# A change to a kernel

A Trainium2 kernel in raw Bass. Each change is traced through the code before it is run; then its result is given, and at the end why.

## The inputs

From the reference program:

~~~python
D_MODEL = 1024
BATCH = 1
SEQ = 512
DEPTH = 2
GRID_W = 64
CTX_LEN = 256
MLA_HEADS = 8
MLA_NOPE = 64
MLA_ROPE = 32
MLA_V = 64
MLA_QK = MLA_NOPE + MLA_ROPE
MLA_WIDTH = MLA_HEADS * MLA_V
Q_RANK = 256
KV_RANK = 128
SC_WIDTH = 256
SC_K = 3
CF_WIDTH = 256
CF_K = 31
D_MIX = MLA_WIDTH + SC_WIDTH + CF_WIDTH
IN_SPLITS = (Q_RANK, KV_RANK, MLA_ROPE, MLA_WIDTH, SC_WIDTH, SC_WIDTH, SC_WIDTH, SC_WIDTH, 2 * CF_WIDTH, CF_WIDTH)
D_IN = Q_RANK + KV_RANK + MLA_ROPE + MLA_WIDTH + 4 * SC_WIDTH + 3 * CF_WIDTH
ROPE_THETA = 10000.0
Q_BLOCK = 128
EPS = 1e-6
LN_EPS = 1e-5
DEPTH_2 = 1
HEAD_DIM = 64
N_HEADS_DIL = 8
N_HEADS_FOX = 8
D_DIL = N_HEADS_DIL * HEAD_DIM
D_FOX = N_HEADS_FOX * HEAD_DIM
D_MIX_2 = D_DIL + D_FOX
D_IN_2 = 3 * D_DIL + 3 * D_FOX + N_HEADS_FOX
DILATED_BRANCHES = ((128, 1), (512, 4), (2048, 16))
SEG = 128
BLOCK_Q = 128
N_BUCKETS = 32
MAX_DISTANCE = 2048
N_GROUPS = 4
EXPERTS_PER_GROUP = 8
N_EXPERTS = N_GROUPS * EXPERTS_PER_GROUP
D_EXPERT = 256
def setup_inputs(seed=0):
    out = dict(first_inputs(seed))
    for name, value in second_inputs(seed + 1).items():
        if name != "x":
            out[name + "_2"] = value
    return out
def setup_inputs(seed=0):
    import zlib
    import numpy as np
    out = dict(_drawn_inputs(seed))
    spreads = {}
    factors = {'q_norm_w': 8.0,
     'kv_norm_w': 5.466,
     'q_head_norm_w': 8.0,
     'k_head_norm_w': 8.0,
     'cf_conv_b': 3.1,
     'cf_ln_w': 4.962,
     'cf_ln_b': 4.354,
     'cf_pw_b': 3.43,
     'out_norm_dil_2': 4.054,
     'out_norm_fox_2': 3.52,
     'ffn_norm_2': 3.076,
     'b_router_group_2': 8.0,
     'b_router_expert_2': 8.0,
     'final_norm_2': 2.739}
    for name, (base, spread) in spreads.items():
        noise = np.random.default_rng([zlib.crc32(name.encode()), seed]).standard_normal(out[name].shape)
        drawn = base * np.exp(spread * noise) if base else spread * noise
        out[name] = __import__('jax').numpy.asarray(drawn.astype(out[name].dtype))
    for name, factor in factors.items():
        out[name] = (out[name] * factor).astype(out[name].dtype)
    return out
~~~

## The kernel

This version passes the check below. Parts that the changes do not touch are left out, as marked.

~~~python
from contextlib import ExitStack
import numpy as np
import concourse.bass as bass
from concourse import mybir
F32 = mybir.dt.float32
U32 = mybir.dt.uint32
I32 = mybir.dt.int32
ACT = mybir.ActivationFunctionType
ALU = mybir.AluOpType
AX = mybir.AxisListType.X
P = 128
D = 1024
KC = D // P
T_X, T_CTX = 512, 256
TILES = {0: 2, 1: 4, 2: 2, 3: 4, 4: 4, 5: 4}
X_AT = {0: 0, 1: 2, 2: 0, 3: 2, 4: 2, 5: 2}
# ... lines 17 to 19 left out
HEADS, NOPE, ROPE, DV = 8, 64, 32, 64
QK = NOPE + ROPE
# ... lines 22 to 30 left out
NEG = -1e30
NE, TOPK, DE = 32, 2, 256
CAP = 64
OVER = 16
NONE = 4096
LOW = -3.0e38
# ... lines 37 to 41 left out
    at, out = 0, {}
# ... lines 43 to 46 left out
ROW, NROW = row_starts(ROWS)
# ... lines 48 to 50 left out
        self.sem, self.counts = sem, counts
    def through(self, i):
        return sum(n for k, n in self.counts.items() if k <= i)
    def at(self, i, j):
        return self.through(i - 1) + j + 1
def free(ap, *dims, off=0):
    return bass.AP(ap.tensor, ap.offset + off, [list(ap.ap[0])] + [list(d) for d in dims])
# ... lines 58 to 111 left out
def build(nc, a, out):
    with ExitStack() as ctx:
        def sb(name, shape, dt=F32):
            return ctx.enter_context(nc.sbuf_tensor(name, shape, dt))
        def sem(name):
            return ctx.enter_context(nc.semaphore(name))
        def event(name, counts):
            return Event(sem(name), counts)
        X = sb("X", [P, 6, D])
        RH = sb("RH", [P, 8, 512])
        RY = sb("RY", [P, 8, 512])
        RK = sb("RK", [P, 6144])
        RM = sb("RM", [P, 10240])
        RING = sb("RING", [P, 3, 4096])
        WS = sb("WS", [P, 3072])
# ... lines 127 to 131 left out
        CST = sb("CST", [P, 6 * P + 160])
        COL = sb("COL", [P, 2, NROW])
# ... lines 134 to 139 left out
        SMALL = sb("SMALL", [P, 96])
        TOK = sb("TOK", [P, 4], U32)
        SLOT = sb("SLOT", [P, 48], U32)
        WROW = sb("WROW", [P, OVER], U32)
        WGT = sb("WGT", [P, 4, 2])
        PS = ctx.enter_context(nc.psum_tensor("PS", [P, 8, 512], F32))
        IDENT, FLIP, BEFORE, TRI, ONES = (CST[:, n * P:(n + 1) * P] for n in range(5))
        COS, SIN, IOTA = CST[:, 640:704], CST[:, 704:768], CST[:, 768:800]
        MEAN = CST[:, 800:928]
        ss, rs = SMALL[:, 0:8], SMALL[:, 8:16]
# ... lines 150 to 154 left out
        DEN = sb("DEN", [P, 2, 16])
        NMX2 = sb("NMX2", [P, 4])
        OSS = sb("OSS", [P, 8])
        HT, YT = RH, RY
        XN = RY[:, :, :].rearrange("p a b -> p (a b)").rearrange("p (t d) -> p t d", t=4)
# ... lines 160 to 164 left out
        SCP = RM[:, 6784:7812].rearrange("p (b t) -> p b t", b=2)
# ... lines 166 to 210 left out
        XCTX = X[:, 0:2, :].rearrange("p a b -> p (a b)")
        DN = [[RK[:, 4096:6144], XCTX], [WS[:, 0:2048], RM[:, 8064:10112]]]
        YP = RING[:, 0:2, :].rearrange("p a b -> p (a b)").rearrange("p (n d) -> p n d", n=8)
        XG = [RM[:, 0:1024], RM[:, 1024:2048], TMPf, WUQf[:, 0:1024]]
# ... lines 215 to 221 stand in the diff
        WR = RM[:, 7680:7680 + 8 * 36].rearrange("p (k c) -> p k c", k=8)
        XTR = [RM[:, 1024 * n:1024 * n + 1024].rearrange("p (k t) -> p k t", k=8) for n in range(4)]
        BR = RM[:, 7968:8004]
# ... lines 225 to 258 left out
        v_ch, a_ch, g_ch = sem("vector_chain"), sem("scalar_chain"), sem("gpsimd_chain")
        a_ms = event("mean_squares_ready", nt)
        g_rs = event("norm_scale_ready", nt)
# ... lines 262 to 303 left out
        p_o = event("output_projected", {0: 4, 1: 8, 3: 8, 4: 16})
# ... lines 305 to 314 left out
        g_sq, p_ss2, v_ss2, g_or, g_w2 = (sem("outputs2_squares"), sem("outputs2_square_sums"), sem("outputs2_mean_squares"),
                                          sem("outputs2_norm"), sem("out_weights2_scaled"))
# ... lines 317 to 323 stand in the diff
        d_fw = sem("final_weight_loaded")
# ... lines 325 to 332 left out
        p_la, a_la, p_fin = sem("last_places_turned"), sem("last_places_copied"), sem("last_rows_placed")
# ... lines 334 to 338 left out
        use = {k: n for n, k in enumerate(plan)}
# ... lines 340 to 390 left out
        def load_rows(engine, dst, rows, sem_, layer=None):
# ... lines 392 to 400 left out
        def _(sp):
# ... lines 402 to 412 left out
            for layer in range(2):
                for m, name in enumerate(("q_head_norm_w", "k_head_norm_w")):
                    sp.dma_start(HW[:, layer, m, :], bass.AP(a[name].tensor, layer * QK, [[0, P], [1, QK]])).then_inc(s_hw, 16)
# ... lines 416 to 419 left out
            for n in range(4, NW):
# ... lines 421 to 425 left out
                if plan[n] == ("in_feat", 0, 3):
                    sp.dma_start(X[:, 2:6, :], a["x"][0].rearrange("(t p) d -> p t d", p=P)).then_inc(s_x[1], 16)
# ... lines 428 to 436 left out
                if plan[n] == ("in2", 4, PARTS2[2]):
                    sp.wait_ge(d_rr, 16)
                    sp.wait_ge(p_o.sem, p_o.at(3, 0))
                    sp.dma_start(BD[:, :, :], bass.AP(rr_d.tensor, 1, [[1, P], [640, 8], [1, 512]])).then_inc(d_tg, 16)
# ... lines 441 to 450 stand in the diff
                if kind == "main":
# ... lines 452 to 463 left out
            sp.wait_ge(p_o.sem, p_o.through(4))
            load_gate_up(1)
            load_gate_up(2, (0,))
            sp.wait_ge(d_xn, 16 * 4)
# ... lines 468 to 474 stand in the diff
            for n in range(3, NP):
# ... lines 476 to 489 left out
            for t in range(4):
                sp.wait_ge(v_fn, t + 1)
                sp.dma_start(out[0].rearrange("(t p) d -> p t d", p=P)[:, t, :], X[:, 2 + t, :]).then_inc(d_out, 16)
            sp.wait_ge(d_out, 16 * 4)
        @block.gpsimd
        def _(g):
            chain = [0]
            def link(ins):
                chain[0] += 1
                ins.then_inc(g_ch, 1)
                g.wait_ge(g_ch, chain[0])
# ... lines 501 to 519 left out
            def rope_key(i, n, t):
# ... lines 521 to 523 left out
                dst = free(head_rows(n), [QK, HEADS], [1, ROPE], off=NOPE)
# ... lines 525 to 592 left out
            for u, s in SLOTS:
# ... lines 594 to 610 left out
                if s == 28:
                    g.wait_ge(d_wr, 16 * 5)
                    g.tensor_tensor(WR, WR, free(COLB[:, :], [1, 8], [0, 36], off=ROWB["ffn_norm_2"]), ALU.mult).then_inc(g_wr, 1)
                if s == 33:
# ... lines 615 to 620 stand in the diff
            wgr, wur, wdr = (a[f"w_expert_{s}_2"][0].rearrange("e (p k) c -> (e p) (k c)", p=P) for s in ("gate", "up", "down"))
            row_at = bass.IndirectOffsetOnAxis
            column = lambda n: TILE_PAIRS[n][1] + (0 if TILE_PAIRS[n][0] == "main" else 16)
            def gather(n):
                rows = row_at(ap=SLOT[:, column(n):column(n) + 1], axis=0)
                g.indirect_dma_start(XG[n % 4], None, xn_d, rows, bounds_check=T_X - 1, oob_is_err=False).then_inc(g_x[n % 4], 16)
            def scatter(n):
                rows = row_at(ap=SLOT[:, 24 + column(n):25 + column(n)], axis=0)
                g.indirect_dma_start(y_d, rows, YO[n % 3], None, bounds_check=TOPK * T_X - 1, oob_is_err=False).then_inc(m_st[n % 3], 16)
            def zero_last():
                for n in (NP - 2, NP - 1):
                    rows = row_at(ap=SLOT[:, 24 + column(n):25 + column(n)], axis=0)
                    g.indirect_dma_start(y_d, rows, YO[2], None, bounds_check=TOPK * T_X - 1, oob_is_err=False).then_inc(m_st[2], 16)
# ... lines 634 to 650 left out
            g.wait_ge(v_sl, 1)
# ... lines 652 to 657 stand in the diff
            over_gate_up(3)
# ... lines 659 to 671 left out
        def _(act):
            chain = [0]
            def link(ins):
                chain[0] += 1
                ins.then_inc(a_ch, 1)
                act.wait_ge(a_ch, chain[0])
# ... lines 678 to 681 left out
            act.dma_start(X[:, 0:2, :], a["ctx"][0].rearrange("(t p) d -> p t d", p=P)).then_inc(s_x[0], 16)
# ... lines 683 to 687 left out
            def columns(layer):
                act.wait_ge(p_col, layer + 2)
                A(COL[:, layer, :], PS[:, layer + 1, 0:NROW], ACT.Copy).then_inc(a_col, 1)
# ... lines 691 to 707 left out
            def hidden(i):
                T = nt[i] * P
# ... lines 710 to 714 left out
            def hidden_tile(i, t):
                act.wait_ge(p_xt.sem, p_xt.at(i, t))
                for k in range(8):
                    src, dst = PS[:, 6 + k // 4, (k % 4) * P:(k % 4 + 1) * P], HT[:, k, t * P:(t + 1) * P]
# ... lines 719 to 724 left out
            def projections(i):
                T = nt[i] * P
# ... lines 727 to 735 left out
                for t in range(nt[i]):
# ... lines 737 to 741 left out
                    A(SQ[:, 256:384], U[:, t, q:q + KV_RANK], ACT.Square, scale=KV_RANK ** -0.5,
                      accum_out=uss[:, 2 * t + 1:2 * t + 2]).then_inc(a_um.sem, 1)
# ... lines 744 to 780 left out
            def low_rank(i):
                T = nt[i] * P
                chunks = (0, 1, 2) if i in FULL else (2,)
                for n, c in enumerate(chunks):
                    act.wait_ge(p_ct.sem, p_ct.at(i, n))
                    col = ROW["q_norm_w"] + c
                    dst = YT[:, c, 0:T] if c < 2 else key_rank(i)[:, 0:T]
# ... lines 788 to 848 left out
                        act.wait_ge(p_t.sem, p_t.at(i, turn[(i, "A", q)]))
# ... lines 850 to 852 left out
            def conv_squares(i):
                T = nt[i] * P
# ... lines 855 to 858 left out
            def conv_scale(i):
                T = nt[i] * P
# ... lines 861 to 863 left out
            def conv_silu(i):
                T = nt[i] * P
# ... lines 866 to 932 left out
            for u, s in SLOTS:
                if s is not None:
                    if s >= 5 and s % 4 == 1:
# ... lines 936 to 939 left out
                        A(TMP[:, o % 2, :], PS[:, 7, :], ACT.Copy).then_inc(a_rd2, 1)
                    if 1 <= s <= 32:
# ... lines 942 to 945 left out
                        A(PT2[0][:, 0:q + 1, :], free(PS[:, 4, :], [P, q + 1], [1, P]), ACT.Copy).then_inc(a_t2, 1)
                    if s < 32:
# ... lines 948 to 951 left out
                        for z in range(2):
# ... lines 953 to 955 left out
                            A(row, row, ACT.Exp, scale=-1.0, bias=NMX2[:, n % 4:n % 4 + 1],
                              accum_out=DEN[:, o % 2, 2 * p + z:2 * p + z + 1]).then_inc(a_e2, 1)
# ... lines 958 to 961 left out
                if u is not None and u % 2 == 1:
                    copied(12 + u // 2)
            def router_rows(n):
                t = 3 - n
                act.wait_ge(p_rt, n + 1)
                A(XTR[t][:, 0:4, :], free(PS[:, 2, :], [P, 4], [1, P]), ACT.Copy).then_inc(a_rt, 1)
            def store_rows(n):
# ... lines 969 to 974 stand in the diff
            router_rows(0)
            store_rows(0)
            store_rows(1)
# ... lines 978 to 993 stand in the diff
                act.wait_ge(m_gu, n + 1)
                A(SG[n % 2], PS[:, n % 2, 0:DE], ACT.Silu).then_inc(m_sg, 1)
            def copies(n):
                act.wait_ge(m_ht, n + 1)
                A(HET[n % 2], free(PS[:, 6, :], [P, 2], [1, P]), ACT.Copy).then_inc(m_hc, 1)
            def rows(n):
# ... lines 1000 to 1002 left out
                A(YO[n % 3][:, 0:512], PS[:, 2, :], ACT.Copy).then_inc(m_ya, 1)
# ... lines 1004 to 1017 stand in the diff
                    half_tile(NP - 1)
                    A(rs[:, 0:1], epsc, ACT.Sqrt)
            for t in range(4):
                act.wait_ge(v_g, t + 1)
                A(XN[:, t, :], X[:, 2 + t, :], ACT.Square, scale=D ** -0.5, accum_out=ss[:, t:t + 1]).then_inc(a_fq, 1)
                act.wait_ge(a_fq, t + 1)
                A(ss[:, t:t + 1], ss[:, t:t + 1], ACT.Sqrt, bias=epsc).then_inc(a_fm, 1)
        @block.vector
        def _(v):
            chain = [0]
            def link(ins):
                chain[0] += 1
                ins.then_inc(v_ch, 1)
                v.wait_ge(v_ch, chain[0])
# ... lines 1032 to 1049 left out
            def norm_rows(i, only=None):
                for n in range(nt[i]) if only is None else only:
                    t = tile_order(i)[n]
                    v.wait_ge(g_rs.sem, g_rs.at(i, n))
                    src, dst = X[:, X_AT[i] + t, :], row_tile(i, t)
                    if i in (1, 3):
                        src = free(src, [512, 2], [1, 512])
                    if i == 5:
                        src, dst = free(src, [1, 8], [8, P]), free(dst, [P, 8], [1, P])
                    v.tensor_scalar(dst, src, rs[:, t:t + 1], None, ALU.mult).then_inc(v_xn.sem, 1)
            def projections(i):
                T = nt[i] * P
# ... lines 1062 to 1073 left out
                for u, c in enumerate(UNITS):
# ... lines 1075 to 1081 left out
                    if c in (4, 5, 6, 7, 10, 11):
                        v.wait_ge(a_u.sem, a_u.at(i, j))
                        dst = (SCP[:, c - 4, 1:1 + T] if c < 6 else YT[:, 4 + c - 6, 0:T] if c < 8
# ... lines 1085 to 1109 left out
            def conv_step(i, s):
                T = nt[i] * P
                L = LAYER[i]
                if s == 0:
                    v.wait_ge(v_f.sem, v_f.at(i, 1))
                for b in range(2):
# ... lines 1116 to 1119 left out
                    if s == 0:
                        bias = COL[:, L, ROW["cf_conv_b"] + b:ROW["cf_conv_b"] + b + 1]
# ... lines 1122 to 1129 left out
            def short_step(i, s):
                T = nt[i] * P
                L = LAYER[i]
# ... lines 1133 to 1156 left out
                            v.wait_ge(p_t.sem, p_t.at(i, turn[(i, "A", q - 2)]))
# ... lines 1158 to 1167 left out
                        v.wait_ge(a_t.sem, a_t.at(i, turn[(i, "A", q)]))
# ... lines 1169 to 1179 left out
            def conv_centre(i):
                T = nt[i] * P
# ... lines 1182 to 1185 left out
            def conv_norm(i):
                T = nt[i] * P
# ... lines 1188 to 1192 left out
            def conv_branch(i, m):
                T = nt[i] * P
# ... lines 1195 to 1271 left out
            for u, s in SLOTS:
# ... lines 1273 to 1308 left out
                if s == 32:
                    norm_rows(5, (0,))
# ... lines 1311 to 1314 left out
            def logits(n):
                t = 3 - n
                v.wait_ge(p_lg, n + 1)
                v.wait_ge(g_rs.sem, g_rs.at(5, n))
# ... lines 1319 to 1331 stand in the diff
            mean_square(7)
            v.tensor_copy(I64[:, 0:32], IOTA)
# ... lines 1334 to 1402 stand in the diff
            v.tensor_reduce(QUOT, free(QCMP, [7, 8], [1, 7]), AX, ALU.add)
            link(v.tensor_tensor(OV, INC, EXT, ALU.subtract))
# ... lines 1405 to 1448 stand in the diff
                    v.wait_ge(m_gu, n - 1)
# ... lines 1450 to 1459 left out
            def down_rows(n):
                v.wait_ge(m_dn, 2 * n + 2)
                if stored(n, n % 3):
# ... lines 1463 to 1469 stand in the diff
                for k in range(TOPK):
                    link(v.scalar_tensor_tensor(xt, YP[:, 2 * t + k, :], WGT[:, t, k:k + 1], xt, ALU.mult, ALU.add))
# ... lines 1472 to 1482 left out
            def last_sums(t):
                v.wait_ge(p_fin, t + 1)
                v.tensor_tensor(X[:, 2 + t, :], X[:, 2 + t, :], free(PS[:, 2 * t, :], [1, D]), ALU.add).then_inc(v_g, 1)
            def final_rows(t):
# ... lines 1487 to 1489 left out
                v.scalar_tensor_tensor(xt, xt, rs[:, t:t + 1], GB[:, :], ALU.mult, ALU.mult).then_inc(v_fn, 1)
# ... lines 1491 to 1503 left out
        def _(pe):
            mm, tr = pe.matmul, pe.transpose
# ... lines 1506 to 1557 left out
            def projections(i):
                if i in (0, 2):
                    pe.wait_ge(a_ht.sem, a_ht.through(i))
                T = nt[i] * P
                j = 0
                def bank():
                    if j >= 2:
                        pe.wait_ge(a_u.sem, a_u.at(i, j - 2))
                    elif i in (1, 3):
                        before = {1: 0, 3: 1}[i]
# ... lines 1568 to 1712 left out
            def conv_mean(i):
                T = nt[i] * P
# ... lines 1715 to 1720 left out
            def conv_variance(i):
                T = nt[i] * P
# ... lines 1723 to 1726 left out
            def pointwise(i, m):
                T = nt[i] * P
# ... lines 1729 to 1881 left out
            def inverses2(o):
# ... lines 1883 to 1885 left out
                for c in range(4):
                    last = tr(PS[:, 7, c * P:(c + 1) * P], TMP[:, o % 2, c * P:(c + 1) * P], IDENT)
                last.then_inc(p_rd2, 1)
            def square_sum2(o):
# ... lines 1890 to 1896 stand in the diff
                    pe.wait_ge(a_w, 23 + z)
                else:
                    pe.wait_ge(v_o.sem, v_o.at(4, z - 2))
                pe.wait_ge(g_w2, c + 1)
# ... lines 1901 to 1909 stand in the diff
                if s is not None and 1 <= s <= 32:
                    turn2(s - 1)
                if u is not None:
                    unit(12 + u // 2, range(4) if u % 2 == 0 else range(4, 8))
                if s in OUT_AT:
                    output2(OUT_AT[s])
                if s is not None and 1 <= s <= 32:
# ... lines 1917 to 1921 left out
            def router_turn(n, c):
# ... lines 1923 to 1925 left out
                if n >= 1:
                    pe.wait_ge((a_rt, v_rt)[c], n)
                pe.wait_ge(v_o.sem, v_o.at(4, 8 + 2 * n + (1 if n < 3 else c)))
# ... lines 1929 to 1935 stand in the diff
                    pe.wait_ge(a_t2, 32)
# ... lines 1937 to 1948 stand in the diff
            router_logits(0)
# ... lines 1950 to 1952 left out
            output2(14)
# ... lines 1954 to 1981 stand in the diff
                    pe.wait_ge(m_xc, n)
                for k in range(8):
                    last = tr(PS[:, 4 + k // 4, (k % 4) * P:(k % 4 + 1) * P], XG[n % 4][:, k * P:(k + 1) * P], IDENT)
                last.then_inc(m_xt, 1)
            def gate_up(n, ks=range(8)):
# ... lines 1987 to 1997 left out
            def turn_hidden(n):
# ... lines 1999 to 2001 left out
                for j in range(2):
                    last = tr(PS[:, 6, j * P:(j + 1) * P], HE[n % 2][:, j * P:(j + 1) * P], IDENT)
                last.then_inc(m_ht, 1)
            def down(n):
                pe.wait_ge(m_hc, n + 1)
                pe.wait_ge((o_dn if TILE_PAIRS[n][0] == "over" else w_dn)[n % 2], 32 * loads_through(n, 2))
                if n >= 1:
# ... lines 2009 to 2015 stand in the diff
                    for j in range(2):
                        for z in range(2):
                            last = mm(PS[64 * z:64 * z + 64, 2 + c, :], HET[n % 2][:, j, 64 * z:64 * z + 64],
                                      DN[n % 2][z][:, 1024 * j + 512 * c:1024 * j + 512 * c + 512], start=(j == 0), stop=(j == 1))
                    last.then_inc(m_dn, 1)
            def place(z, t, c):
                return mm(PS[:, 2 * t + c, :], LAST_T[z][:, t * P:(t + 1) * P], YO[(NP - 2 + z) % 3][:, 512 * c:512 * c + 512],
                          start=(z == 0), stop=(z == 1))
# ... lines 2024 to 2032 stand in the diff
                down(n)
# ... lines 2034 to 2055 left out
def constants():
    eye = np.eye(P, dtype=np.float32)
    before = np.triu(np.ones((P, P), np.float32), 1)
# ... lines 2059 to 2098 left out
~~~

## The check

Each version is built for the chip and then run in the instruction-level simulator with its race detector on. The run must end, and the outputs must be finite and agree with the reference within bounds. A version can fail by a data race, a semaphore race, a deadlock, NaN or inf, wrong values, a read of memory that it has not written, or a refusal by the build. The simulator fills memory that was never written with NaN and refuses most reads of bytes that still belong to an earlier tile. The race detector takes semaphore waits and drains, with what follows from them, as order. Queue order serves between TensorE's matmuls and transposes, except in the row-tile case below; on another engine it does not order a compute instruction's write after an earlier compute instruction's read, whatever the distance. It also counts as data races, when nothing orders them, two engines on one PSUM bank and 32-partition quadrant, reads included; two matmuls from different row tiles of one tiling mode into one bank and quadrant; and two Pool instructions in which different Q7 cores both read or both write the same 16 partitions, the cores being counted from each operand's start partition. A wait on an engine's compute instruction covers its earlier compute instructions. Most reads of SBUF or PSUM bytes last written under another tensor's name are refused, padding included.

## Change 1, to the kernel above

~~~diff
--- before.py
+++ after.py
@@ -215,7 +215,9 @@
         XGT = [RM[:, 2048 + 1024 * n:3072 + 1024 * n].rearrange("p (k s) -> p k s", k=8) for n in range(2)]
         YO = [RM[:, 4096:5120], RM[:, 5120:6144], WUKV[:, :]]
         LAST_T = [WPWf[:, 0:512], WUQf[:, 1024:1536]]
-        LAST, PART = [WS[:, 2048:2560], WS[:, 0:512]], WS[:, 2560:3072]
+        LAST, PART = [WS[:, 2048:2560], WS[:, 2560:3072]], RM[:, 5120:5632]
+        OHM, VTM = WS[:, 768:1280], WS[:, 1280:1792]
+        OHF, VTF = RM[:, 6144:6656], WS[:, 1792:2048]
         HE = [RM[:, 6144 + 256 * n:6400 + 256 * n] for n in range(2)]
         HET = [RM[:, 6656 + 256 * n:6912 + 256 * n].rearrange("p (j s) -> p j s", j=2) for n in range(2)]
         SG = [RM[:, 7168 + 256 * n:7424 + 256 * n] for n in range(2)]
@@ -317,7 +319,7 @@
         d_xn, d_wr = sem("normed_rows_stored"), sem("router_weights")
         p_rt, a_rt, v_rt, g_wr = (sem("router_rows_turned"), sem("router_rows_copied_scalar"), sem("router_rows_copied_vector"),
                                   sem("router_weights_scaled"))
-        a_xn, v_l = sem("last_rows_normed"), sem("router_logits_scaled")
+        a_xn, g_xn, v_l = sem("last_rows_normed"), sem("third_rows_normed"), sem("router_logits_scaled")
         p_lg, v_lg, a_lg = sem("router_logits"), sem("router_vector"), sem("router_exp")
         p_rk, v_pos, p_sl, v_sl, v_wr = (sem("ranks"), sem("slot_factors_ready"), sem("slots_summed"), sem("slots_ready"),
                                          sem("overflow_rows_ready"))
@@ -441,10 +443,10 @@
                 load_chunk(n)
             sp.wait_ge(v_mx2, 32)
             sp.dma_start(FFW, a["ffn_norm_2"][0].rearrange("(p k) -> p k", k=8)).then_inc(d_wr, 16)
-            sp.dma_start(WR[:, :, 0:4], a["w_router_group_2"][0].rearrange("(k p) c -> p k c", p=P)).then_inc(d_wr, 16)
-            sp.dma_start(WR[:, :, 4:36], a["w_router_expert_2"][0].rearrange("(k p) c -> p k c", p=P)).then_inc(d_wr, 16)
-            sp.dma_start(BR[:, 0:4], bass.AP(a["b_router_group_2"].tensor, 0, [[0, P], [1, 4]])).then_inc(d_wr, 16)
-            sp.dma_start(BR[:, 4:36], bass.AP(a["b_router_expert_2"].tensor, 0, [[0, P], [1, 32]])).then_inc(d_wr, 16)
+            sp.dma_start(WR[:, :, 32:36], a["w_router_group_2"][0].rearrange("(k p) c -> p k c", p=P)).then_inc(d_wr, 16)
+            sp.dma_start(WR[:, :, 0:32], a["w_router_expert_2"][0].rearrange("(k p) c -> p k c", p=P)).then_inc(d_wr, 16)
+            sp.dma_start(BR[:, 32:36], bass.AP(a["b_router_group_2"].tensor, 0, [[0, P], [1, 4]])).then_inc(d_wr, 16)
+            sp.dma_start(BR[:, 0:32], bass.AP(a["b_router_expert_2"].tensor, 0, [[0, P], [1, 32]])).then_inc(d_wr, 16)
             wg, wu, wd = (a[f"w_expert_{s}_2"][0].rearrange("e (p k) c -> e p (k c)", p=P) for s in ("gate", "up", "down"))
             def load_gate_up(n, experts=(0, 1)):
                 kind, m = TILE_PAIRS[n]
@@ -468,7 +470,7 @@
             load_gate_up(2, (1,))
             sp.wait_ge(p_ss2, 8)
             sp.dma_start(GB[:, :], bass.AP(a["final_norm_2"].tensor, 0, [[0, P], [1, D]])).then_inc(d_fw, 16)
-            sp.wait_ge(p_sl, 1)
+            sp.wait_ge(p_sl, 2)
             sp.wait_ge(v_wr, 2)
             sp.wait_ge(m_xt, 1)
             load_down(1)
@@ -615,6 +617,8 @@
                     row_root(5, 1)
             output_root(7)
             row_root(5, 2)
+            g.wait_ge(g_rs.sem, g_rs.at(5, 2))
+            g.tensor_scalar(free(XN[:, 1, :], [P, 8], [1, P]), free(X[:, 3, :], [1, 8], [8, P]), rs[:, 1:2], None, ALU.mult).then_inc(g_xn, 1)
             row_root(5, 3)
             g.wait_ge(p_pv2, 32)
             link(g.memset(YO[2], 0.0))
@@ -652,6 +656,7 @@
             for n in range(4):
                 gather(n)
             g.wait_ge(v_wr, 1)
+            g.wait_ge(v_sl, 2)
             g.wait_ge(m_xt, 1)
             gather(4)
             zero_last()
@@ -969,6 +974,8 @@
                 t = 3 - n
                 if n == 3:
                     act.wait_ge(a_xn, 1)
+                elif n == 2:
+                    act.wait_ge(g_xn, 1)
                 else:
                     act.wait_ge(v_xn.sem, v_xn.at(5, n))
                 act.dma_start(xn_d.rearrange("(t p) d -> p t d", p=P)[:, t, :], XN[:, t, :]).then_inc(d_xn, 16)
@@ -978,16 +985,16 @@
             row_scale(5, (2,))
             router_rows(1)
             router_rows(2)
-            store_rows(2)
             router_rows(3)
             row_scale(5, (3,))
+            store_rows(2)
             act.wait_ge(g_rs.sem, g_rs.at(5, 3))
             A(free(XN[:, 0, :], [P, 8], [1, P]), free(X[:, 2, :], [1, 8], [8, P]), ACT.Copy, scale=rs[:, 0:1]).then_inc(a_xn, 1)
             store_rows(3)
-            act.wait_ge(v_lg, 1)
+            act.wait_ge(v_lg, 5)
             for t in range(4):
                 e = RM[:, 9600 + 64 * t:9664 + 64 * t]
-                A(e[:, 0:4], RM[:, 8064 + 64 * t:8068 + 64 * t], ACT.Exp, bias=e[:, 8:9], accum_out=e[:, 9:10])
+                A(e[:, 0:4], RM[:, 8352 + 64 * t:8356 + 64 * t], ACT.Exp, bias=e[:, 8:9], accum_out=e[:, 9:10])
             every = RM[:, 9600:9856]
             A(free(every, [64, 4], off=10), free(every, [64, 4], off=11), ACT.Exp).then_inc(a_lg, 1)
             def half_tile(n):
@@ -1004,14 +1011,13 @@
                 if n == NP - 1:
                     act.wait_ge(m_dn, 2 * n + 2)
                     A(YO[n % 3][:, 512:1024], PS[:, 3, :], ACT.Copy).then_inc(m_yv, 1)
-            act.wait_ge(p_la, 1)
-            for z in range(2):
-                last = A(LAST_T[z], PS[:, 6 + z, :], ACT.Copy)
-            last.then_inc(a_la, 1)
             half_tile(0)
             for n in range(NP):
                 if n + 1 < NP - 1:
                     half_tile(n + 1)
+                if n < 2:
+                    act.wait_ge(p_la, n + 1)
+                    A(LAST_T[n], PS[:, 7, :], ACT.Copy).then_inc(a_la, 1)
                 copies(n)
                 rows(n)
                 if n == NP - 2:
@@ -1319,13 +1325,59 @@
                 v.scalar_tensor_tensor(RM[:, LOGITS + 64 * t:LOGITS + 64 * t + 36], PS[:, 4 + n % 2, 64 * t:64 * t + 36], rs[:, t:t + 1], BR,
                                        ALU.mult, ALU.add).then_inc(v_l, 1)
             TOKF, THR, UNIT, I64 = WS[:, 0:4], WS[:, 4:11], WS[:, 16:48], WS[:, 48:112]
-            VAL, VALM = WS[:, 112:128], WS[:, 128:144]
+            VAL = WS[:, 112:128]
             FAR, RANK, QUOT, REST, FIRST, OVSUM, OVAT = (WS[:, 144 + 8 * n:152 + 8 * n] for n in range(7))
             EXT, INC, OV = (WS[:, 208 + 32 * n:240 + 32 * n] for n in range(3))
-            CMP, QCMP, OHO, OHR, VT = WS[:, 320:544], WS[:, 544:600], WS[:, 608:736], WS[:, 768:1280], WS[:, 1280:2048]
+            CMP, QCMP, OHO = WS[:, 320:544], WS[:, 544:600], WS[:, 608:736]
             ENDS, ENDED = WS[:, 2048:2560], WS[:, 2560:2576]
             ROUTE, LOGITS, PICK, EXPS = 8064, 8320, 8576, 9600
             SUMS = RM[:, 8832:9088]
+            ROUTE, LOGITS, PICK, SCRATCH, EXPS = 8064, 8320, 8576, 9856, 9600
+            SUMS = RM[:, 8832:9088]
+            SCR = RM[:, 9088:9152]
+            ONEHOT = RM[:, PICK:PICK + 256]
+            PRD = RM[:, SCRATCH:SCRATCH + 256]
+            def tiles(base, *dims, off=0):
+                return free(RM[:, base:base + 256], [64, 4], *dims, off=off)
+            words = lambda t, o, n: RM[:, ROUTE + 64 * t + o:ROUTE + 64 * t + o + n]
+            def choose(n, part):
+                t = 3 - n
+                seen = RM[:, LOGITS + 64 * t:LOGITS + 64 * t + 40]
+                masked = RM[:, SCRATCH + 64 * t:SCRATCH + 64 * t + 32]
+                if part == 0:
+                    v.wait_ge(v_l, n + 1)
+                    link(v.max(words(t, 8, 8), seen[:, 32:40]))
+                    link(v.max_index(words(t, 16, 8).bitcast(U32), words(t, 8, 8), seen[:, 32:40]))
+                    link(v.tensor_copy(words(t, 24, 1), words(t, 16, 1).bitcast(U32)))
+                    link(v.tensor_scalar(words(t, 28, 4), IOTA[:, 0:4], words(t, 24, 1), 1.0, ALU.is_equal, ALU.subtract))
+                    link(v.scalar_tensor_tensor(free(masked, [8, 4], [1, 8]), free(words(t, 28, 4), [1, 4], [0, 8]), -NEG,
+                                                free(seen, [8, 4], [1, 8]), ALU.mult, ALU.add))
+                else:
+                    link(v.max(words(t, 40, 8), masked))
+                    link(v.max_index(words(t, 48, 8).bitcast(U32), words(t, 40, 8), masked))
+                    link(v.tensor_copy(words(t, 56, 2), words(t, 48, 2).bitcast(U32)))
+                    one = ONEHOT[:, 64 * t:64 * t + 64]
+                    link(v.tensor_tensor(free(one, [32, 2], [1, 32]), free(IOTA, [0, 2], [1, 32]), free(words(t, 56, 2), [1, 2], [0, 32]),
+                                         ALU.is_equal))
+                    own = SUMS[:, 32 * t:32 * t + 32]
+                    last = v.tensor_tensor(own, one[:, 0:32], one[:, 32:64], ALU.add)
+                    if n in (1, 2):
+                        link(last)
+                        before = SUMS[:, 96:128] if n == 1 else SUMS[:, 128:160]
+                        last = v.tensor_tensor(SUMS[:, 96 + 32 * n:128 + 32 * n], before, own, ALU.add)
+                    last.then_inc(v_lg, 1)
+                    for c in range(2):
+                        v.tensor_tensor(free(VTM, [64, 2], [32, 2], [1, 16], off=128 * t + 16 * c), free(one, [32, 2], [1, 2], [2, 16]),
+                                        free(VAL, [1, 2], [0, 2], [0, 16], off=8 * c + 2 * t), ALU.mult)
+            def places(n, tiles_):
+                t = 3 - n
+                w = 2 * tiles_
+                v.wait_ge(p_rk, n + 1)
+                link(v.tensor_tensor(free(PRD, [32, w], [1, 32], off=64 * t), free(ONEHOT, [32, w], [1, 32], off=64 * t),
+                                     free(PS[:, 6, :], [32, tiles_], [0, 2], [1, 32], off=32 * t), ALU.mult))
+                link(v.tensor_reduce(RANK[:, 2 * t:2 * t + w], free(PRD, [32, w], [1, 32], off=64 * t), AX, ALU.add))
+                v.tensor_tensor(free(OHM, [64, w], [1, 64], off=128 * t), free(I64, [0, w], [1, 64]),
+                                free(RANK, [1, w], [0, 64], off=2 * t), ALU.is_equal).then_inc(v_pos, 1)
             router_rows(0)
             residual2(13)
             norm_rows(5, (1,))
@@ -1334,69 +1386,39 @@
             v.tensor_scalar(I64[:, 32:64], IOTA, 32.0, None, ALU.add)
             v.tensor_scalar(THR, IOTA[:, 0:7], float(CAP), float(CAP), ALU.mult, ALU.add)
             v.memset(UNIT, 1.0)
+            v.memset(tiles(LOGITS, [1, 4], off=36), LOW)
             link(v.tensor_copy(TOKF, TOK[:, :]))
             link(v.tensor_scalar(free(VAL, [2, 4], [1, 2]), free(TOKF, [1, 4], [0, 2]), -float(NONE), None, ALU.add))
-            v.scalar_tensor_tensor(free(VAL, [2, 4], [1, 2], off=8), free(IOTA, [0, 4], [1, 2]), float(T_X), free(VAL, [2, 4], [1, 2]),
-                                   ALU.mult, ALU.add)
+            link(v.scalar_tensor_tensor(free(VAL, [2, 4], [1, 2], off=8), free(IOTA, [0, 4], [1, 2]), float(T_X), free(VAL, [2, 4], [1, 2]),
+                                        ALU.mult, ALU.add))
             router_rows(1)
             logits(0)
+            choose(0, 0)
+            choose(0, 1)
             residual2(14)
+            logits(1)
             router_rows(2)
-            logits(1)
-            norm_rows(5, (2,))
-            SCR = RM[:, 9088:9152]
-            def tiles(base, *dims, off=0, dt=None):
-                ap = RM[:, base:base + 256]
-                return free(ap if dt is None else ap.bitcast(dt), [64, 4], *dims, off=off)
-            words = lambda t, o, n: RM[:, ROUTE + 64 * t + o:ROUTE + 64 * t + o + n]
-            PRD = RM[:, 9856:10112]
-            EID = lambda *dims: tiles(ROUTE, *dims, off=56)
-            ONEHOT = RM[:, PICK:PICK + 256]
-            v.memset(tiles(ROUTE, [1, 8]), LOW)
-            v.memset(SUMS[:, 128:160], 0.0)
+            choose(1, 0)
+            choose(1, 1)
+            places(0, 1)
             residual2(15)
+            logits(2)
+            choose(2, 0)
             router_rows(3)
-            logits(2)
+            choose(2, 1)
+            places(1, 1)
             logits(3)
-            v.wait_ge(v_l, 4)
-            link(v.tensor_copy(tiles(ROUTE, [1, 4]), tiles(LOGITS, [1, 4])))
-            for t in range(4):
-                last = v.max(words(t, 8, 8), words(t, 0, 8))
-            link(last)
-            for t in range(4):
-                last = v.max_index(words(t, 16, 8).bitcast(U32), words(t, 8, 8), words(t, 0, 8))
-            link(last)
-            link(v.tensor_copy(tiles(ROUTE, [1, 8], off=24), tiles(ROUTE, [1, 8], off=16, dt=U32)))
-            group = free(SCR, [4, 4], [1, 4])
-            link(v.tensor_tensor(group, free(IOTA, [0, 4], [1, 4]), tiles(ROUTE, [0, 4], off=24), ALU.is_equal))
-            for t in range(4):
-                last = v.tensor_tensor(free(PRD, [8, 4], [1, 8], off=32 * t), free(RM[:, LOGITS:LOGITS + 256], [8, 4], [1, 8], off=64 * t + 4),
-                                       free(SCR, [1, 4], [0, 8], off=4 * t), ALU.mult)
-            link(last)
-            link(v.tensor_reduce(tiles(ROUTE, [1, 8], off=32), free(PRD, [32, 4], [1, 8], [8, 4]), AX, ALU.add))
-            for t in range(4):
-                last = v.max(words(t, 40, 8), words(t, 32, 8))
-            link(last)
-            for t in range(4):
-                last = v.max_index(words(t, 48, 8).bitcast(U32), words(t, 40, 8), words(t, 32, 8))
-            link(last)
-            link(v.tensor_copy(EID([1, 2]), tiles(ROUTE, [1, 2], off=48, dt=U32)))
-            link(v.scalar_tensor_tensor(EID([1, 2]), tiles(ROUTE, [0, 2], off=24), 8.0, EID([1, 2]), ALU.mult, ALU.add))
-            for k in range(2):
-                last = v.tensor_tensor(free(ONEHOT, [64, 4], [1, 32], off=32 * k), free(IOTA, [0, 4], [1, 32]),
-                                       tiles(ROUTE, [0, 32], off=56 + k), ALU.is_equal)
-            link(last)
-            link(v.tensor_tensor(free(SUMS, [32, 4], [1, 32]), free(ONEHOT, [64, 4], [1, 32]), free(ONEHOT, [64, 4], [1, 32], off=32), ALU.add))
-            link(v.tensor_tensor(free(SUMS, [64, 2], [1, 32], off=160), free(SUMS, [64, 2], [1, 32]), free(SUMS, [64, 2], [1, 32], off=32), ALU.add))
-            link(v.tensor_tensor(free(SUMS, [32, 2], [1, 32], off=192), free(SUMS, [0, 2], [1, 32], off=160), free(SUMS, [160, 2], [1, 32], off=64), ALU.add))
+            choose(3, 0)
+            choose(3, 1)
+            places(3, 2)
             v.tensor_scalar(tiles(EXPS, [1, 1], off=8), tiles(ROUTE, [1, 1], off=8), -1.0, None, ALU.mult)
             v.tensor_tensor(tiles(EXPS, [1, 1], off=11), tiles(ROUTE, [1, 1], off=41), tiles(ROUTE, [1, 1], off=40), ALU.subtract).then_inc(v_lg, 1)
-            v.wait_ge(p_rk, 1)
-            for k in range(2):
-                v.tensor_tensor(free(PRD, [64, 4], [1, 32], off=32 * k), free(ONEHOT, [64, 4], [1, 32], off=32 * k),
-                                free(PS[:, 1, :], [32, 4], [1, 32]), ALU.mult)
-            link(v.tensor_tensor(free(CMP, [7, 32], [1, 7]), free(PS[:, 1, :], [1, 32], [0, 7], off=128), free(THR, [0, 32], [1, 7]), ALU.is_gt))
-            v.tensor_reduce(RANK, free(PRD, [32, 8], [1, 32]), AX, ALU.add)
+            v.wait_ge(p_sl, 1)
+            v.tensor_scalar(free(SLOT[:, :], [24, 2], [1, 16]), free(PS[:, 7, :], [16, 2], [1, 16], off=256), float(NONE), None, ALU.add).then_inc(v_sl, 1)
+            v.wait_ge(v_sl, 1)
+            v.tensor_scalar(SLOT[:, 14:16], PS[:, 7, 270:272], float(NONE), float(T_X - 1), ALU.add, ALU.min)
+            v.wait_ge(p_rk, 5)
+            link(v.tensor_tensor(free(CMP, [7, 32], [1, 7]), free(PS[:, 6, :], [1, 32], [0, 7], off=128), free(THR, [0, 32], [1, 7]), ALU.is_gt))
             link(v.tensor_reduce(EXT, free(CMP, [7, 32], [1, 7]), AX, ALU.add))
             v.tensor_tensor(free(QCMP, [7, 8], [1, 7]), free(RANK, [1, 8], [0, 7]), free(THR, [0, 8], [1, 7]), ALU.is_ge)
             link(v.tensor_tensor_scan(INC, UNIT, EXT, 0.0, ALU.mult, ALU.add))
@@ -1405,44 +1427,40 @@
             v.scalar_tensor_tensor(REST, QUOT, -float(CAP), RANK, ALU.mult, ALU.add)
             v.tensor_scalar(FIRST, QUOT, 0.0, None, ALU.is_equal)
             link(v.tensor_tensor(free(PRD, [32, 8], [1, 32]), free(ONEHOT, [32, 8], [1, 32]), free(OV, [0, 8], [1, 32]), ALU.mult))
-            v.tensor_tensor(free(VALM, [8, 2], [1, 8]), free(VAL, [8, 2], [1, 8]), free(FIRST, [0, 2], [1, 8]), ALU.mult)
-            v.tensor_tensor(free(OHR, [64, 8], [1, 64]), free(I64, [0, 8], [1, 64]), free(REST, [1, 8], [0, 64]), ALU.is_equal)
+            v.tensor_tensor(free(OHF, [64, 8], [1, 64]), free(I64, [0, 8], [1, 64]), free(REST, [1, 8], [0, 64]), ALU.is_equal)
             link(v.tensor_reduce(OVSUM, free(PRD, [32, 8], [1, 32]), AX, ALU.add))
             link(v.scalar_tensor_tensor(FAR, FIRST, 100.0, OVSUM, ALU.mult, ALU.add))
             link(v.scalar_tensor_tensor(OVAT, QUOT, -1.0, FAR, ALU.add, ALU.add))
             link(v.tensor_tensor(free(OHO, [16, 8], [1, 16]), free(IOTA, [0, 8], [1, 16]), free(OVAT, [1, 8], [0, 16]), ALU.is_equal))
             for c in range(2):
-                v.tensor_tensor(free(VT, [96, 8], [48, 2], [1, 16], off=24 * c), free(ONEHOT, [32, 8], [1, 2], [2, 16]),
-                                free(VALM, [1, 8], [0, 2], [0, 16], off=8 * c), ALU.mult)
-            for c in range(2):
-                last = v.tensor_tensor(free(VT, [96, 8], [48, 2], [1, 8], off=24 * c + 16), free(OHO, [16, 8], [8, 2], [1, 8]),
+                last = v.tensor_tensor(free(VTF, [32, 8], [16, 2], [1, 8], off=8 * c), free(OHO, [16, 8], [8, 2], [1, 8]),
                                        free(VAL, [1, 8], [0, 2], [0, 8], off=8 * c), ALU.mult)
             last.then_inc(v_pos, 1)
-            link(v.tensor_tensor(free(ENDS, [32, OVER], [1, 32]), free(INC, [0, OVER], [1, 32]), free(IOTA, [1, OVER], [0, 32]), ALU.is_le))
-            link(v.tensor_reduce(ENDED, free(ENDS, [32, OVER], [1, 32]), AX, ALU.add))
-            v.scalar_tensor_tensor(WROW[:, :], ENDED, float(P), free(TOKF, [0, OVER]), ALU.mult, ALU.add).then_inc(v_wr, 1)
-            v.wait_ge(p_sl, 1)
-            v.tensor_scalar(SLOT[:, :], PS[:, 1, 256:304], float(NONE), None, ALU.add).then_inc(v_sl, 1)
-            v.wait_ge(a_lg, 1)
-            total = free(SCR, [1, 4], [1, 1], off=40)
-            link(v.tensor_scalar(total, tiles(EXPS, [1, 1], off=10), 1.0, None, ALU.add))
-            link(v.tensor_tensor(total, total, tiles(EXPS, [1, 1], off=9), ALU.mult))
-            link(v.reciprocal(WGT[:, :, 0:1], total))
-            link(v.tensor_tensor(WGT[:, :, 1:2], WGT[:, :, 0:1], tiles(EXPS, [1, 1], off=10), ALU.mult))
-            link(v.tensor_tensor(free(SCR, [4, 8], [1, 4], off=16), free(ONEHOT, [32, 8], [1, 4], off=28), free(FIRST, [1, 8], [0, 4]), ALU.mult))
-            link(v.tensor_tensor(free(SCR, [4, 8], [1, 4], off=16), free(SCR, [4, 8], [1, 4], off=16),
-                                 free(WGT[:, :, :].rearrange("p t k -> p (t k)"), [1, 8], [0, 4]), ALU.mult))
-            v.tensor_scalar(SLOT[:, 14:16], PS[:, 1, 270:272], float(NONE), float(T_X - 1), ALU.add, ALU.min)
-            for z in range(2):
-                for k, dst in enumerate((LAST[z], PART)):
-                    last = v.tensor_tensor(free(dst, [P, 4], [64, 2], [1, 64]), free(OHR, [P, 4], [0, 2], [1, 64], off=64 * k),
-                                           free(SCR, [8, 4], [1, 2], [0, 64], off=16 + 4 * k + 2 * z), ALU.mult)
-                link(last)
-                last = v.tensor_tensor(LAST[z], LAST[z], PART, ALU.add)
-                if z == 0:
+            def overflow_rows():
+                link(v.tensor_tensor(free(ENDS, [32, OVER], [1, 32]), free(INC, [0, OVER], [1, 32]), free(IOTA, [1, OVER], [0, 32]), ALU.is_le))
+                link(v.tensor_reduce(ENDED, free(ENDS, [32, OVER], [1, 32]), AX, ALU.add))
+                v.scalar_tensor_tensor(WROW[:, :], ENDED, float(P), free(TOKF, [0, OVER]), ALU.mult, ALU.add).then_inc(v_wr, 1)
+                v.wait_ge(p_sl, 2)
+                v.tensor_scalar(free(SLOT[:, :], [24, 2], [1, 8], off=16), free(PS[:, 7, :], [8, 2], [1, 8], off=288), float(NONE), None,
+                                ALU.add).then_inc(v_sl, 1)
+            def last_tables():
+                v.wait_ge(a_lg, 1)
+                total = free(SCR, [1, 4], [1, 1], off=40)
+                link(v.tensor_scalar(total, tiles(EXPS, [1, 1], off=10), 1.0, None, ALU.add))
+                link(v.tensor_tensor(total, total, tiles(EXPS, [1, 1], off=9), ALU.mult))
+                link(v.reciprocal(WGT[:, :, 0:1], total))
+                link(v.tensor_tensor(WGT[:, :, 1:2], WGT[:, :, 0:1], tiles(EXPS, [1, 1], off=10), ALU.mult))
+                link(v.tensor_tensor(free(SCR, [4, 8], [1, 4]), free(ONEHOT, [32, 8], [1, 4], off=28),
+                                     free(WGT[:, :, :].rearrange("p t k -> p (t k)"), [1, 8], [0, 4]), ALU.mult))
+                for z in range(2):
+                    for k, dst in enumerate((LAST[z], PART)):
+                        last = v.tensor_tensor(free(dst, [P, 4], [64, 2], [1, 64]), free(OHM, [P, 4], [0, 2], [1, 64], off=64 * k),
+                                               free(SCR, [8, 4], [1, 2], [0, 64], off=4 * k + 2 * z), ALU.mult)
                     link(last)
-            last.then_inc(v_wr, 1)
-            v.wait_ge(v_wr, 2)
+                    last = v.tensor_tensor(LAST[z], LAST[z], PART, ALU.add)
+                    if z == 0:
+                        link(last)
+                last.then_inc(v_wr, 1)
             def tile_turned(n):
                 v.wait_ge(m_xt, n + 1)
                 if n >= 2:
@@ -1463,7 +1481,9 @@
                     v.wait_ge(m_st[n % 3], 16 * stored(n, n % 3))
                 v.tensor_copy(YO[n % 3][:, 512:1024], PS[:, 3, :]).then_inc(m_yv, 1)
             tile_turned(0)
+            overflow_rows()
             tile_turned(1)
+            last_tables()
             def pair_sums(t):
                 v.wait_ge(d_g[t], 32)
                 xt = X[:, 2 + t, :]
@@ -1890,7 +1910,7 @@
                 pe.wait_ge(g_sq, o + 1)
                 pe.wait_ge(a_rd2, o + 1)
                 mm(PS[:, 7, 0:2], SQ2[o % 2][:, 0:P], ONES[:, 0:2], start=True, stop=True).then_inc(p_ss2, 1)
-            def output2(z):
+            def output2(z, ms=range(4)):
                 half, k = divmod(z, 8)
                 t, c = 3 - k // 2, k % 2
                 if z < 2:
@@ -1901,9 +1921,10 @@
                 pe.wait_ge(v_ao2, 4 * half + k // 2 + 1)
                 w = chunk_view(("out2", 4, c))
                 y = (YD, YF)[half]
-                for m in range(4):
+                for m in ms:
                     last = mm(PS[:, z % 2, :], y[:, m, t * P:(t + 1) * P], w[:, 4 * half + m, :], start=(m == 0), stop=(m == 3))
-                last.then_inc(p_o.sem, 1)
+                if ms[-1] == 3:
+                    last.then_inc(p_o.sem, 1)
             for u, s in SLOTS:
                 if s is not None and s < 32:
                     scores2(s)
@@ -1929,7 +1950,7 @@
                 for k in range(4 * c, 4 * c + 4):
                     last = tr(PS[:, 2 + c, (k % 4) * P:(k % 4 + 1) * P], X[:, 2 + t, k * P:(k + 1) * P], IDENT)
                 return last
-            def router_logits(n):
+            def router_logits(n, ks=range(8)):
                 t = 3 - n
                 if n == 0:
                     pe.wait_ge(g_wr, 1)
@@ -1937,12 +1958,52 @@
                     pe.wait_ge(v_t2, 32)
                 if n >= 2:
                     pe.wait_ge(v_l, n - 1)
-                pe.wait_ge(a_rt, n + 1)
-                for k in range(8):
+                if ks[0] == 0:
+                    pe.wait_ge(a_rt, n + 1)
+                for k in ks:
                     if k == 4:
                         pe.wait_ge(v_rt, n + 1)
                     last = mm(PS[:, 4 + n % 2, 64 * t:64 * t + 36], XTR[t][:, k, :], WR[:, k, :], start=(k == 0), stop=(k == 7))
-                last.then_inc(p_lg, 1)
+                if ks[-1] == 7:
+                    last.then_inc(p_lg, 1)
+            SUMS = RM[:, 8832:9088]
+            def ranks(n):
+                t = 3 - n
+                pe.wait_ge(v_lg, n + 1)
+                own = SUMS[:, 32 * t:32 * t + 32]
+                before = SUMS[:, 96:128] if n == 1 else SUMS[:, 64 + 32 * n:96 + 32 * n]
+                last = mm(PS[:, 6, 32 * t:32 * t + 32], BEFORE, own, start=True, stop=(n == 0))
+                if n >= 1:
+                    last = mm(PS[:, 6, 32 * t:32 * t + 32], ONES, before, start=False, stop=True)
+                last.then_inc(p_rk, 1)
+            def totals():
+                mm(PS[:, 6, 128:160], ONES, SUMS[:, 0:32], start=True, stop=False)
+                mm(PS[:, 6, 128:160], ONES, SUMS[:, 160:192], start=False, stop=True).then_inc(p_rk, 1)
+            def main_slots(n):
+                t = 3 - n
+                for k in range(2):
+                    j = 2 * t + k
+                    for z in range(2):
+                        last = mm(PS[64 * z:64 * z + 64, 7, 256:288], OHM[:, 64 * j:64 * j + 64], VTM[:, 64 * j + 32 * z:64 * j + 32 * z + 32],
+                                  start=(n == 0 and k == 0), stop=(n == 3 and k == 1))
+                if n == 3:
+                    last.then_inc(p_sl, 1)
+            def overflow_slots():
+                pe.wait_ge(v_pos, 4)
+                for j in range(8):
+                    for z in range(2):
+                        last = mm(PS[64 * z:64 * z + 64, 7, 288:304], OHF[:, 64 * j:64 * j + 64], VTF[:, 32 * j + 16 * z:32 * j + 16 * z + 16],
+                                  start=(j == 0), stop=(j == 7))
+                last.then_inc(p_sl, 1)
+            def turn_last(z):
+                if z == 0:
+                    pe.wait_ge(v_wr, 2)
+                    pe.wait_ge(v_sl, 2)
+                else:
+                    pe.wait_ge(a_la, 1)
+                for t in range(4):
+                    last = tr(PS[:, 7, t * P:(t + 1) * P], LAST[z][:, t * P:(t + 1) * P], IDENT)
+                last.then_inc(p_la, 1)
             router_turn(0, 0)
             router_turn(0, 1).then_inc(p_rt, 1)
             output2(13)
@@ -1954,28 +2015,25 @@
             router_logits(1)
             router_turn(2, 0)
             router_turn(2, 1).then_inc(p_rt, 1)
-            output2(15)
+            ranks(0)
+            output2(15, range(2))
+            router_logits(2)
             router_turn(3, 0).then_inc(p_rt, 1)
-            router_logits(2)
+            output2(15, range(2, 4))
+            ranks(1)
+            pe.wait_ge(v_pos, 1)
+            main_slots(0)
+            router_logits(3, range(4))
             router_turn(3, 1).then_inc(p_rt, 1)
-            router_logits(3)
-            pe.wait_ge(v_lg, 1)
-            SUMS = RM[:, 8832:9088]
-            mm(PS[:, 1, 0:160], BEFORE, SUMS[:, 0:160], start=True, stop=False)
-            mm(PS[:, 1, 32:64], ONES, SUMS[:, 0:32], start=False, stop=False)
-            mm(PS[:, 1, 64:160], ONES, SUMS[:, 160:256], start=False, stop=True).then_inc(p_rk, 1)
-            pe.wait_ge(v_pos, 1)
-            for j in range(8):
-                for z in range(2):
-                    last = mm(PS[64 * z:64 * z + 64, 1, 256:304], WS[:, 768 + 64 * j:832 + 64 * j],
-                              WS[:, 1280 + 96 * j + 48 * z:1328 + 96 * j + 48 * z], start=(j == 0), stop=(j == 7))
-            last.then_inc(p_sl, 1)
-            pe.wait_ge(v_sl, 1)
-            pe.wait_ge(v_wr, 2)
-            for z in range(2):
-                for t in range(4):
-                    last = tr(PS[:, 6 + z, t * P:(t + 1) * P], LAST[z][:, t * P:(t + 1) * P], IDENT)
-            last.then_inc(p_la, 1)
+            router_logits(3, range(4, 8))
+            ranks(2)
+            pe.wait_ge(v_pos, 2)
+            main_slots(1)
+            ranks(3)
+            totals()
+            pe.wait_ge(v_pos, 3)
+            main_slots(2)
+            main_slots(3)
             def turn_tile(n):
                 pe.wait_ge(g_x[n % 4], 16 * (n // 4 + 1))
                 if n >= 1:
@@ -2009,7 +2067,7 @@
                     pe.wait_ge(m_ya, n)
                     pe.wait_ge(m_yv, n)
                 if n == NP - 1:
-                    pe.wait_ge(a_la, 1)
+                    pe.wait_ge(a_la, 2)
                     place(0, 3, 1)
                     place(0, 0, 0)
                 for c in range(2):
@@ -2024,9 +2082,12 @@
             turn_tile(0)
             gate_up(0)
             turn_tile(1)
+            overflow_slots()
             for n in range(NP):
                 if n + 1 < NP:
                     gate_up(n + 1, range(8) if n + 2 < NP else range(4))
+                if n < 2:
+                    turn_last(n)
                 turn_hidden(n)
                 if n + 2 < NP:
                     turn_tile(n + 2)
~~~

### Trace

1. The hunks, in order.
- Buffers: LAST[1] moves to WS 2560:3072 and PART to RM 5120:5632. New are OHM (WS 768:1280), VTM (WS 1280:1792), OHF (RM 6144:6656) and VTF (WS 1792:2048).
- A new semaphore g_xn.
- SP: WR and BR hold experts in columns 0:32 and groups in 32:36. `load_down(1)` waits for p_sl 2.
- Pool: writes XN[:, 1] and increments g_xn, and waits for v_sl 2 before `gather(4)`.
- Scalar: `store_rows(2)` waits for g_xn and moves later. The Exp waits for v_lg 5 and reads RM 8352 + 64t. The LAST_T copies come from bank 7, one per p_la.
- Vector: new `choose`, `places`, `overflow_rows`, `last_tables`. Routing runs per tile, ranks are read from bank 6, slots from bank 7.
- PE: `output2` and `router_logits` can be split. New `ranks` and `totals` (bank 6), `main_slots`, `overflow_slots` and `turn_last` (bank 7). The wait on a_la becomes 2.

2. Semaphore counts.
- v_lg: `choose(n, 1)` gives 1 to 4 and the EXPS line gives 5. The waits are n + 1 and 5.
- p_rk: `ranks` gives 1 to 4 and `totals` gives 5. The waits are 1, 2, 4, 5.
- v_pos: three `places` calls give 1 to 3 and VTF gives 4. The waits are 1, 2, 3, 4.
- p_sl, v_sl, v_wr, p_la and a_la each reach 2.
Each has one incrementing engine and every wait value is reached. The vector increment of v_xn for tile 2 is gone; whether a left-out line waits on it cannot be seen.

3. Is there a wait cycle in the tail? The vector's `overflow_rows` waits for p_sl 2. PE gets there through `gate_up(0)`, `turn_tile(1)` (`m_xc` 1, apparently from `tile_turned(0)`, which precedes `overflow_rows`) and `pe.wait_ge(v_pos, 4)`, raised earlier still. `turn_last(0)` needs v_wr 2 from `last_tables`, which needs a_lg 1, which needs v_lg 5 and the scalar's earlier waits, g_xn 1 among them. The printed lines form no cycle.

4. Bank 6, first trip. The vector order is `choose(1, 0)`, `choose(1, 1)`, `places(0, 1)`, `residual2(15)`.
- `choose(1, 1)` raises v_lg to 2.
- `places(0, 1)` does `v.wait_ge(p_rk, 1)` and reads `free(PS[:, 6, :], [32, tiles_], [0, 2], [1, 32], off=32 * t)` with t = 3: columns 96:128, all 128 partitions.
- PE's `ranks(1)` does `pe.wait_ge(v_lg, 2)` and writes `PS[:, 6, 64:96]`, all 128 partitions.
Does anything order this read and this write?

5. The read is not held until after the write. Its only PE wait is p_rk 1, which `ranks(0)` raises, and `ranks(1)` comes later on PE.

6. Is the write held until after the read? These are PE's waits between `ranks(0)` and `ranks(1)`:
- `output2(15, ...)`: `v_o.at(4, 13)`, g_w2 2, v_ao2 8.
- `router_logits(2)`: v_l 1, a_rt 3, v_rt 3. The vector's `router_rows(2)` precedes `choose(1, 0)`.
- `router_turn(3, 0)`: a_rt 3 and `v_o.at(4, 14)`. `residual2(14)` precedes `logits(1)`.
- `ranks(1)`: v_lg 2, raised before `places(0, 1)` starts.
Every vector event here lies before the read. `pe.wait_ge(v_pos, 1)`, which would cover it, stands after `ranks(1)`.
Lines 1923 to 1925 of `router_turn` are left out. They run before `output2(15, range(2, 4))`. The next vector step after `places(0, 1)` is `residual2(15)`, which consumes output 15, so a wait there on that step or a later one could not be met. The unchanged lines were written for a v_pos with a single increment after all logits, so they hold no wait on it either.
The columns are disjoint, but the Trainium skill, "PSUM — Partial Sum Buffer", states that two engines on one bank and quadrant collide even at different addresses. The check counts the pair as a race. The suspicion holds: a VectorE read and a TensorE write of bank 6 are unordered.

7. Later trips on bank 6.
- `ranks(2)` waits for v_lg 3 from `choose(2, 1)`, which precedes `places(1, 1)`. That read of columns 64:96 meets the write of 32:64, and `pe.wait_ge(v_pos, 2)` again follows the write. This is a second race.
- `ranks(3)` comes after v_pos 2 and waits for v_lg 4, so both earlier reads are covered.
- `totals()` writes 128:160 with no wait, while `places(3, 2)` reads 0:64 after p_rk 4 only. This is a third race.
- The CMP read waits for p_rk 5, and `turn_hidden(0)` follows `pe.wait_ge(v_wr, 2)`, so that pair is ordered.

8. Bank 7.
- `main_slots(0)` follows v_lg 1, which comes after the vector's `mean_square(7)`.
- The SLOT reads follow p_sl 1 and precede v_pos 4, which gates `overflow_slots`.
- The read at offset 288 follows p_sl 2 and raises v_sl 2, which gates `turn_last(0)`.
- `turn_last(1)` waits for a_la 1, and each scalar copy waits for p_la.
- `start=(n == 0 and k == 0)` is true for both z, which write different quadrants as column tiles. No other start touches bank 7 until the group ends.
This bank is guarded on every access.

9. Values. SUMS[96:128] is tile 3's count. n = 1 writes [128:160] = tiles 3 + 2, and n = 2 writes [160:192] = tiles 3 + 2 + 1. `ranks` takes 96:128, 128:160 and 160:192 as `before`, and `totals` adds [0:32] to [160:192]. Each `start=True` clears bits and leaves data, so tile 1's ranks survive until `places(3, 2)` reads t = 0 and 1 with w = 4. `seen[:, 32:40]` is four group logits plus four words of LOW from the memset, which the next `link` covers. The mask is (equal − 1) × 1e30 + logit, which is finite. 8352 = LOGITS + 32 addresses the group logits.

10. Aliases.
- OHF lies over HE. The vector passes `v.wait_ge(p_sl, 2)` before the expert loop, so PE's reads of OHF are done.
- PART lies in YO[1]. The scalar's `rows(1)` follows `down(1)`, which is behind PE's wait on v_wr 2.
- PRD shares 9856 with `masked`. The linked `max_index` precedes each overwrite.
- `load_down(1)` overwrites WS 0:2048 and RM 8064:10112 after p_sl 2 and v_wr 2, and v_wr 2 follows a_lg.
- The unlinked VTM writes are covered by the next v_pos increment.

11. Pool's write of XN[:, 1]. It waits for `g_rs.at(5, 2)` before reading `rs[:, 1:2]`, all operands are SBUF from partition 0, and the store waits for g_xn. It can run earlier than the old vector write did. Whether those bytes of RY are still read is decided by left-out lines.

12. Legality. In `places` with tiles_ = 1 the PSUM operand has dims (1, 2, 32) against (2, 32): equal element counts, one PSUM input. The Trainium skill does not say whether the builder objects to differing dims, so no verdict rests on it.

13. Weighing. The unordered pair of `places(0, 1)` and `ranks(1)` on bank 6 exists on every schedule and comes first. The pairs of step 7 repeat it. A refusal by the build or a race on XN is only possible and rests on unseen lines. The run is expected to stop on a PSUM bank data race in bank 6.

Verdict before the run: it fails with a data race (chance of passing: 4 in 100).

### Result

The version failed with a data race.

~~~text
PsumBankConflict: PSUM bank conflict (core 0): PE WRITE(PS) and the earlier DVE READ(PS) both use PSUM bank 6, partitions 0-31, and nothing orders them: the earlier instruction is DVE instruction #956 and engine PE is only synchronized with DVE instructions through #953.
Prior Instruction I-4726 : DVE TensorTensor wait:S[ranks]>=1 out=[dt.float32@RM_set+10048:[[10240, 128], [1, 64]]] in=[dt.float32@RM_set+8768:[[10240, 128], [1, 64]], dt.float32@PS_set+3168:[[4096, 128], [32, 1], [0, 2], [1, 32]]] op=AluOpType.mult  update:S[vector_chain]++1
Current Instruction I-9263 :  PE Matmult wait:S[router_vector]>=2 out=[dt.float32@PS_set+3136:[[4096, 128], [1, 32]]] in=[dt.float32@RM_set+8896:[[10240, 128], [1, 32]], dt.float32@CST_set+256:[[928, 128], [1, 128]]] start_tensor_calc=True stop_tensor_calc=False tile_size=(128, 128) tile_position=(0, 0) 
~~~

## Trying a fix

Steps 4 to 6 found this. DVE #956 is the multiply in `places(0, 1)`, reading PS offset 3168, bank 6 columns 96:128. I-9263 is `ranks(1)` writing offset 3136 behind v_lg 2 only. PE must wait on v_pos first; step 7's pairs need it too.

~~~diff
--- before.py
+++ after.py
@@ -2021,16 +2021,16 @@
             router_turn(3, 0).then_inc(p_rt, 1)
             output2(15, range(2, 4))
+            pe.wait_ge(v_pos, 1)
             ranks(1)
-            pe.wait_ge(v_pos, 1)
             main_slots(0)
             router_logits(3, range(4))
             router_turn(3, 1).then_inc(p_rt, 1)
             router_logits(3, range(4, 8))
+            pe.wait_ge(v_pos, 2)
             ranks(2)
-            pe.wait_ge(v_pos, 2)
             main_slots(1)
             ranks(3)
+            pe.wait_ge(v_pos, 3)
             totals()
-            pe.wait_ge(v_pos, 3)
             main_slots(2)
             main_slots(3)
~~~

Each v_pos increment follows the linked read of bank 6, so every later bank 6 write is ordered. No cycle appears: `places` needs p_rk 1, 2 and 4, all raised before the moved waits, and p_rk 5 is read only after v_pos 3. Counts stay unchanged. The remaining risk is a fault hidden behind this one, likeliest in Pool's write of XN[:, 1] or in lines left out. Chance of passing: 77 in 100.

The patched version passed the check.

The pass confirms that the race of step 4 is gone and that the moved waits make no cycle; the patched version was not run on a chip. The patch cures the fault. It gives up the overlap of `ranks(1)`, `ranks(2)` and `totals()` with the `places` call before each, its reduce and OHM write included. The second and third swaps were not tested alone. No further place to mend shows in the printed lines.

## Why change 1 failed

The rule is in the check and in the Trainium skill, "PSUM — Partial Sum Buffer", which agree: two engines on one bank and quadrant collide even at disjoint columns. Before the change, all rank matmuls ended before the single p_rk increment, and PE's next write to that bank waited for v_pos. By that page, when the two accesses overlap in time, a chip raises error 1004 and the read mostly returns wrong data.

The trace in hindsight. Step 6 decided it, on the pair named in step 4, and the message confirms both. The two further pairs of step 7 were not run to a message; the patched version orders both with the same kind of wait.

Step 6 inferred that the left-out `router_turn` lines hold no covering wait; the message bears that out for `places(0, 1)`. Steps 2, 3 and 11 rested partly on left-out lines; the patched version leaves those unchanged and passes, which closes them for the check. Step 12's doubt is settled: the build accepted the operand. Step 2 misnames one tile: the v_xn increment that is gone is the third in order, and by `t = 3 - n` it belongs to tile 1, whose XN[:, 1] Pool now writes.

To carry over. When one PSUM stage is split into per-tile pieces that share a bank, check that each piece's matmul is ordered against every other piece's read of that bank, one way or the other: the matmul behind a wait that covers the read, or the read behind a wait that covers the matmul. Disjoint columns in one bank and quadrant do not separate two engines.
